# A change to a kernel

A Trainium2 kernel in raw Bass. Each change is traced through the code before it is run; then its result is given, and at the end why.

## The inputs

From the reference program:

~~~python
D_MODEL = 1024
BATCH = 1
SEQ = 256
DEPTH = 1
A_HEADS = 4
A_HEAD_DIM = 128
A_WIDTH = A_HEADS * A_HEAD_DIM
A_CHUNK = 128
B_WIDTH = 512
B_KERNEL = 31
C_HEADS = 8
C_NOPE = 64
C_ROPE = 32
C_QK_DIM = C_NOPE + C_ROPE
C_VDIM = 64
C_Q_RANK = 384
C_KV_RANK = 256
Q_BLOCK = 128
ROPE_THETA = 10000.0
N_BRANCHES = 3
N_EXPERTS = 16
EXPERT_FF = 1536
CAPACITY_FACTOR = 2
EPS = 1e-6
IN_SIZES = (
    A_WIDTH,
    A_WIDTH,
    A_WIDTH,
    A_WIDTH,
    4 * A_HEADS,
    2 * B_WIDTH,
    C_Q_RANK,
    C_KV_RANK,
    C_ROPE,
    N_BRANCHES * D_MODEL,
)
IN_WIDTH = int(sum(IN_SIZES))
IN_OFFSETS = tuple(int(o) for o in np.cumsum(IN_SIZES)[:-1])
DEPTH_2 = 2
N_A = DEPTH_2 // 2
N_B = DEPTH_2 - N_A
CHUNK = 128
D_GATE = D_MODEL
N_GROUPS = 8
GROUP_DIM = D_GATE // N_GROUPS
N_HEADS = 8
HEAD_DIM = 64
V_DIM = 2 * HEAD_DIM
QK_WIDTH = N_HEADS * 2 * HEAD_DIM
V_WIDTH = N_HEADS * V_DIM
D_FF = int(math.ceil(8 * D_MODEL / 3 / 256) * 256)
_drawn_inputs = setup_inputs
def setup_inputs(seed=0):
    out = dict(first_inputs(seed))
    for name, value in second_inputs(seed + 1).items():
        if name != "x":
            out[name + "_2"] = value
    return out
def setup_inputs(seed=0):
    import zlib
    import numpy as np
    out = dict(_drawn_inputs(seed))
    spreads = {}
    factors = {'a_norm_g': 25.452,
     'conv_ln_g': 19.686,
     'conv_ln_b': 19.896,
     'cq_norm_g': 8.0,
     'ckv_norm_g': 8.0,
     'q_norm_g': 8.0,
     'k_norm_g': 5.775,
     'a_v_norm_2': 66.96,
     'b_norm_2': 11.618,
     'b_lambda_2': 6.084,
     'b_subln_2': 95.764,
     'conv_b': 3.9,
     'ffn_norm_g': 8.0,
     'a_b_sp_2': 23.208,
     'ffn_norm_2': 3.753,
     'a_norm_2': 6.074,
     'kv_norm_2': 2.894}
    for name, (base, spread) in spreads.items():
        noise = np.random.default_rng([zlib.crc32(name.encode()), seed]).standard_normal(out[name].shape)
        drawn = base * np.exp(spread * noise) if base else spread * noise
        out[name] = __import__('jax').numpy.asarray(drawn.astype(out[name].dtype))
    for name, factor in factors.items():
        out[name] = (out[name] * factor).astype(out[name].dtype)
    return out
~~~

## The kernel

This version passes the check below. Parts that the changes do not touch are left out, as marked.

~~~python
import math
from contextlib import ExitStack
import concourse.bass as bass
from concourse import mybir
F32 = mybir.dt.float32
F32R = mybir.dt.float32r
ALU = mybir.AluOpType
ACT = mybir.ActivationFunctionType
AX = mybir.AxisListType
P = 128
SEQ = 256
T = SEQ // P
# ... lines 13 to 24 left out
N_EXP, E_FF = 16, 1536
# ... lines 26 to 63 left out
class Stream:
    def __init__(self, ctx, nc, name, ring, hi_bufs, lo_bufs, width=2048):
        self.width = width
        self.ring, self.slots, self.hi_bufs, self.lo_bufs = ring, ring.shape[1], hi_bufs, lo_bufs
        self.hi = self.lo = None
        self.landed = [ctx.enter_context(nc.semaphore(f"{name}_landed{i}")) for i in range(self.slots)]
# ... lines 70 to 72 left out
        self.used = ctx.enter_context(nc.semaphore(f"{name}_used"))
        self.pieces, self.pitch, self.arrive, self.lows = [], [], [], []
        self.n_pool = self.n_dve = 0
        self.slot_sum = [0] * self.slots
# ... lines 77 to 79 left out
    def add(self, pieces, by_dve=False, pitch=None):
# ... lines 81 to 83 left out
        self.slot_sum[g % self.slots] += 16 * len(pieces)
        self.arrive.append(self.slot_sum[g % self.slots])
        if by_dve:
# ... lines 87 to 94 left out
    def load(self, sp, g):
        if g >= self.slots:
            sp.wait_ge(*self.lows[g - self.slots])
        for off, nk, n, src in self.pieces[g]:
            if self.pitch[g] is None:
                dst = self.ring[:, g % self.slots, off:off + nk * n].rearrange("p (k n) -> p k n", n=n)
            else:
                dst = self.ring[:, g % self.slots, 0:nk * self.pitch[g]].rearrange("p (k n) -> p k n", k=nk)[:, :, off:off + n]
            sp.dma_start(dst, src).then_inc(self.landed[g % self.slots], 16)
    def split_hi(self, act, g):
# ... lines 105 to 107 left out
        act.wait_ge(self.landed[g % self.slots], self.arrive[g])
        if g >= self.hi_bufs:
            act.wait_ge(self.used, g - self.hi_bufs + 1)
        act.activation(self.hi[:, g % self.hi_bufs, 0:n], self.ring[:, g % self.slots, 0:n],
                       ACT.Copy).then_inc(self.hi_ready, 1)
    def split_lo(self, eng, g):
# ... lines 114 to 117 left out
        if g >= self.lo_bufs and self.lo_bufs < self.hi_bufs:
            eng.wait_ge(self.used, g - self.lo_bufs + 1)
        eng.tensor_tensor(self.lo[:, g % self.lo_bufs, 0:n], self.ring[:, g % self.slots, 0:n],
# ... lines 121 to 130 left out
def dense_granule(pe, st, g, outs, hi, lo, k0, n, first, last, turned=None, part=None):
# ... lines 132 to 136 left out
    for k in range(begin, end):
        if turned is not None:
            pe.wait_ge(turned[0], turned[1][k0 + k])
        for t in range(T):
            mm = three_products(pe, outs[t], hi[:, k0 + k, t * P:(t + 1) * P], lo[:, k0 + k, t * P:(t + 1) * P],
                                whi[:, k, :], wlo[:, k, :], first and k == 0, last and k == nk - 1)
    if end == nk:
        mm.then_inc(st.used, 1)
# ... lines 145 to 188 left out
def mixer(nc, m, I):
    with ExitStack() as ctx:
        def sb(name, shape, dt=F32):
            return ctx.enter_context(nc.sbuf_tensor("sb_" + name, shape, dt))
        def sem(name):
            return ctx.enter_context(nc.semaphore(name))
        ring = m.mid[:, :].rearrange("p (s n) -> p s n", s=6)
        st = Stream(ctx, nc, "mix", ring[:, :, :], 5, 5, GRAN)
# ... lines 197 to 231 left out
        n_gran = len(st.pieces)
        used_up = [0]
        def early(*shape):
# ... lines 235 to 237 left out
            view = m.ring[:, used_up[0]:used_up[0] + n]
# ... lines 239 to 243 left out
        def late_room(*shape):
# ... lines 245 to 247 left out
            view = m.ring2[0:shape[0], used2[0]:used2[0] + n]
# ... lines 249 to 255 left out
        assert used2[0] == SLOT
# ... lines 257 to 330 left out
        m.mixer_sems = range(st.landed[0].num, x1_ready.num + 1)
        slots = [(name, i) for name in order for i in range(len(blocks[name]))]
        slots.sort(key=lambda s: blocks[s[0]][s[1]][0])
        at_slot = {s: g for g, s in enumerate(slots)}
        assert [blocks[name][i][0] for name, i in slots] == list(range(n_gran))
        first_parts = {g: [] for g in range(n_gran)}
        second_parts = {g: [] for g in range(n_gran)}
# ... lines 338 to 380 left out
        for g, (name, i) in enumerate(slots):
# ... lines 382 to 386 left out
            for _ in range(0 if g < HALF0 else 2 if g % 3 == 0 and not crowded & {w for w, _ in first_parts[g] + second_parts[g]} else 1):
                if half_taps[0] or half_taps[1]:
                    ahead = g < HALF1 or len(half_taps[0]) >= len(half_taps[1])
                    taps.append(half_taps[0 if half_taps[0] and ahead else 1].pop(0))
# ... lines 391 to 394 left out
            if g + LOOK < n_gran:
# ... lines 396 to 403 left out
        by_dve = {f"y{b}{h}" for b in "abc" for h in range(2)} | {"out0", "out1"}
        evac_at, na, nd = {}, 0, 0
        for name in order:
            if name in by_dve:
# ... lines 408 to 428 left out
        def _(sp):
            sp.dma_start(m.x[:, :, :], I["x"][0].rearrange("(t p) d -> p t d", p=P)).then_inc(x_in, 16)
            for g in range(n_gran):
                st.load(sp, g)
                if g == n_gran - 2:
# ... lines 434 to 437 left out
            for i in range(1, EARLY):
                if i == RING:
                    sp.wait_ge(yblo, 4)
                elif i == RING + 1:
                    sp.wait_ge(merged_ready, 2)
                elif i == RING + 3:
                    sp.wait_ge(*st.lows[max(g for g in range(n_gran) if g % st.slots < st.slots // 2)])
                load_expert(sp, m, I, 0, i)
            sp.wait_ge(*st.lows[max(g for g in range(n_gran) if g % st.slots >= st.slots // 2)])
            load_group(sp, m, I, 0, 0)
        @block.scalar
        def _(act):
            first = P + 8
            act.dma_start(m.consts[:, 0:first], I["c_consts"][:, 0:first]).then_inc(const_in, 16)
            act.dma_start(m.cols[:, :], I["v_cols"]).then_inc(const_in, 16)
            act.dma_start(m.consts[:, first:], I["c_consts"][:, first:]).then_inc(rows_in, 16)
# ... lines 454 to 469 left out
            for what, v in steps:
                if what == "split":
                    st.split_hi(act, v)
                elif what == "evac" and v not in by_dve:
                    b = zbanks(v)
                    n = blocks[v][0][3]
                    act.wait_ge(st.used, last_gran(v) + 1)
# ... lines 477 to 598 left out
                elif what == "b5":
                    act.wait_ge(st.used, last_gran("gt5") + 1)
# ... lines 601 to 825 left out
        def _(dve):
# ... lines 827 to 859 left out
            for what, v in steps:
                if what == "split":
                    st.split_lo(dve, v)
                elif what == "evac" and v in ("u0", "u1"):
                    b, j = zbanks(v), int(v[1])
                    dve.wait_ge(st.used, last_gran(v) + 1)
# ... lines 866 to 876 left out
                elif what == "evac" and v in by_dve:
                    b = zbanks(v)
                    dve.wait_ge(st.used, last_gran(v) + 1)
# ... lines 880 to 1102 left out
                                             m.half[:, 0:1].to_broadcast([P, T * C_HEADS]), ALU.pow)
                    if a == 0:
                        link(ins)
                        ins = pool.tensor_scalar(hscl[:, :, :], hrs[:, 0, :, :], float(C_QK) ** -0.5, None, ALU.mult)
                    ins.then_inc(hrs_ready, 1)
                elif what == "m4":
                    pool.wait_ge(hsum_ready, T * (v + 1))
                    link(pool.tensor_scalar(hst[:, 1, :], hst[:, 0, :], 1.0 / A_DIM, EPS, ALU.mult, ALU.add))
                    pool.tensor_tensor(hst[:, 2, :], hst[:, 1, :], m.half[:, 0:T], ALU.pow).then_inc(hrstd_ready, 1)
                elif what == "b2":
                    pool.wait_ge(bvar_ready, 1)
                    link(pool.tensor_scalar(bvar[:, :], bmv[:, :, 1], EPS, None, ALU.add))
                    pool.tensor_tensor(brstd[:, :], bvar[:, :], m.half[:, 0:T], ALU.pow).then_inc(brstd_ready, 1)
            pool.wait_ge(m.sumsq_ready, 2 * T)
            link(pool.tensor_tensor(m.sumsq[:, :], m.sumsq2[:, 0, :], m.sumsq2[:, 1, :], ALU.add))
            norm_pool(pool, m, 1)
FJ = E_FF // (P // CAP)
FB = FJ // P
GK = 2
SLOT = GK * E_FF
RING, RING2, MID = 4, 3, 2
NGU = 8
# ... lines 1125 to 1130 stand in the diff
def expert_unit(m, u):
    if u == SPARE:
        return m.spare[:, :]
    if u < RING:
        room = m.ring
    elif u < RING + RING2:
        room, u = m.ring2, u - RING
    elif u < RING + RING2 + MID:
        room, u = m.mid, u - RING - RING2
    else:
        room, u = m.e_ring, u - RING - RING2 - MID
    return room[:, u * SLOT:(u + 1) * SLOT]
def load_expert(sp, m, I, e, i, unit=None):
    w = I["w_e_gate"] if i < 4 else I["w_e_up"]
# ... lines 1145 to 1150 stand in the diff
    sp.dma_start(expert_unit(m, NGU)[:, b0 * D:(b0 + nb) * D], src[:, 0, :]).then_inc(m.e_landed[NGU + i], 16)
    dst = m.e_ring[:, 0:3 * SLOT].rearrange("p (j n) -> p j n", j=3)[:, :, b0 * D:(b0 + nb) * D]
    sp.dma_start(dst, src[:, 1:, :]).then_inc(m.e_landed[NGU + i], 16)
def load_group(sp, m, I, e, j):
    src = I["w_e_down"][0, e, :, :].rearrange("(j p b) n -> p j (b n)", b=FB, p=P)[:, j, :]
    sp.dma_start(expert_unit(m, NGU + j), src).then_inc(m.e_landed[NGU + j // JP], 16)
def experts(nc, m, I, st):
    with ExitStack() as ctx:
        def sb(name, shape, dt=F32):
            return ctx.enter_context(nc.sbuf_tensor("sb_" + name, shape, dt))
        def sem(name):
            return ctx.enter_context(nc.semaphore(name))
        ps = m.ps
        J = P // CAP
        ACC = (0, 1, 2, 3)
        GATE, UP, DOWN = 4, 5, (6, 7)
        LAST = N_EXP - 1
        xgT = sb("xgT", [P, DC, N_EXP * CAP])
        late = m.rows[:, 0:CAP]
        smx, ssum = sb("smx", [P, 2, T]), sb("ssum", [P, 2, T])
        aff = sb("aff", [P, T, N_EXP])
        work, sel, rank = (m.xs[0:N_EXP, 1, i * SEQ:(i + 1) * SEQ] for i in range(3))
# ... lines 1173 to 1180 left out
        xgs = m.consts[:, at:at + DC * CAP].rearrange("p (k c) -> p k c", k=DC)
        hotgs, sg, hs, hT, gs, ysb = m.hotgs, m.sg, m.sg, m.hT, m.gs, m.ysb
        late_in = sem("late_in")
        landed = m.e_landed
        smx_ready, exp_ready, aff_ready, affT_ps, rank_ready, rank_ps, hot0_ready, first_ps, hot_ready, hotg_ready, xn_ready = (
            sem(s) for s in ("smx_ready", "exp_ready", "aff_ready", "affT_ps", "rank_ready", "rank_ps", "hot0_ready", "first_ps",
                             "hot_ready", "hotg_ready", "xn_ready"))
        dve_step = sem("e_dve_step")
        gather_ps, xg_act, xg_dve = sem("gather_ps"), sem("xg_act"), sem("xg_dve")
        used, xgs_ready, hotgs_ready, g_ps, gs_ready, sg_ready, h_ready, hT_ps, hT_ready, y0_ps, y_act, y_dve, scattered = (
            sem(s) for s in ("e_used", "xgs_ready", "hotgs_ready", "g_ps", "gs_ready", "sg_ready", "h_ready", "hT_ps", "hT_ready",
                             "y0_ps", "y_act", "y_dve", "scattered"))
        gain = col(m, "ffn_pk")
        def by_rows(x):
            return x.rearrange("p (q k) -> p k q", k=DC)
        block = ctx.enter_context(nc.Block())
        @block.sync
        def _(sp):
            def load(e, i):
                sp.wait_ge(used, e * NS + (i + 1 - NS))
                if i < NGU:
                    load_expert(sp, m, I, e, i)
# ... lines 1203 to 1208 stand in the diff
                load_group(sp, m, I, 0, j)
            load_expert(sp, m, I, 1, 0, SPARE)
            sp.sem_clear(m.mixer_sems)
# ... lines 1212 to 1221 stand in the diff
        @block.scalar
        def _(act):
            act.wait_ge(smx_ready, 1)
            for t in range(T):
                ins = act.activation(aff[:, t, :], ps[:, LOGIT, t * N_EXP:(t + 1) * N_EXP], ACT.Exp,
                                     bias=smx[:, 1, t:t + 1], scale=m.rstd[:, t:t + 1], accum_out=ssum[:, 0, t:t + 1])
            ins.then_inc(exp_ready, 1)
            for t in range(T):
                act.activation(xn[:, :, t, :], by_rows(m.x[:, t, :]), ACT.Copy, scale=m.rstd[:, t:t + 1]).then_inc(xn_ready, 1)
            def hidden(e):
                act.wait_ge(used, e * NS + 4)
                act.activation(sg[:, :], ps[:, GATE, 0:FJ], ACT.Silu).then_inc(sg_ready, 1)
            def out(e):
                act.wait_ge(g_ps, e + 1)
                act.activation(gs, ps[:, UP, 0:SEQ], ACT.Copy).then_inc(gs_ready, 1)
                act.wait_ge(y0_ps, e + 1)
                act.activation(ysb[:, 0:BANK], ps[:, DOWN[0], :], ACT.Copy).then_inc(y_act, 1)
            hidden(0)
            out(0)
            for n in range(0, DC, 2):
                c = turns[n]
                act.wait_ge(gather_ps, n + 1)
                act.activation(xgT[:, c, CAP:], ps[:, DOWN[n % 2], CAP:], ACT.Copy, scale=gain[:, c:c + 1]).then_inc(xg_act, 1)
            with act.Fori(1, LAST) as e:
                hidden(e)
                out(e)
            hidden(LAST)
        @block.tensor
        def _(pe):
            def start_sum(t, h):
                pe.matmul(ps[:, ACC[2 * t + h], :], m.ident, m.x[:, t, h * BANK:(h + 1) * BANK], start=True, stop=True)
            start_sum(1, 0)
            pe.wait_ge(aff_ready, T)
            for t in range(T):
                mm = pe.transpose(ps[0:N_EXP, AFF, t * P:(t + 1) * P], aff[:, t, :], m.ident)
            mm.then_inc(affT_ps, 1)
            for t, h in ((1, 1), (0, 0), (0, 1)):
                start_sum(t, h)
            for h in range(WARM):
                pe.matmul(ps[:, GATE, :], m.ident, m.x[:, 0, 0:BANK], start=True, stop=True)
            pe.wait_ge(rank_ready, 1)
            for t in range(T):
                mm = pe.transpose(ps[:, RANK, t * N_EXP:(t + 1) * N_EXP], rank[:, t * P:(t + 1) * P], m.ident[0:N_EXP, 0:N_EXP])
            mm.then_inc(rank_ps, 1)
            pe.wait_ge(hot0_ready, 1)
            pe.wait_ge(xn_ready, T)
            for c in range(DC):
                for t in range(T):
                    mm = pe.matmul(ps[:, FIRST, c * CAP:(c + 1) * CAP], xn[:, c, t, :], hot0[:, t, :],
                                   start=t == 0, stop=t == T - 1)
            mm.then_inc(first_ps, 1)
            def scatter(h):
                for t in range(T):
# ... lines 1275 to 1285 stand in the diff
                            mm = pe.matmul(ps[j * CAP:(j + 1) * CAP, GATE if i < 4 else UP, 0:FJ], xgs[:, k, :],
                                           rows[:, q * E_FF + j * FJ:q * E_FF + (j + 1) * FJ],
                                           start=k == 0, stop=k == DC - 1)
                    mm.then_inc(used, 1)
            def out(e):
                pe.wait_ge(h_ready, e + 1)
                for b in range(FB):
                    mm = pe.transpose(ps[:, GATE, b * P:(b + 1) * P], hs[:, :].rearrange("c (p b) -> c b p", b=FB)[:, b, :], m.ident)
                mm.then_inc(hT_ps, 1)
                pe.wait_ge(hotgs_ready, e + 1)
                for t in range(T):
                    mm = pe.transpose(ps[:, UP, t * P:(t + 1) * P], hotgs[:, t, :, :].rearrange("p j c -> p (j c)"), m.ident)
                mm.then_inc(g_ps, 1)
                pe.wait_ge(hT_ready, e + 1)
                for i in range(NGU, NS):
                    pe.wait_ge(landed[i], e * (16 * JP) + 16 * JP)
                    for h in range(2):
                        for b in range(FB):
                            for q in range(JP):
                                j = (i - NGU) * JP + q
                                mm = pe.matmul(ps[j * CAP:(j + 1) * CAP, DOWN[h], :], hT[:, b, j * CAP:(j + 1) * CAP],
                                               expert_unit(m, NGU + j)[:, b * D + h * BANK:b * D + (h + 1) * BANK],
                                               start=b == 0, stop=b == FB - 1)
                        if i == NS - 1 and h == 0:
                            mm.then_inc(y0_ps, 1)
                    mm.then_inc(used, 1)
                pe.wait_ge(gs_ready, e + 1)
                pe.wait_ge(y_act, e + 1)
                scatter(0)
                pe.wait_ge(y_dve, e + 1)
                scatter(1)
            hidden(0)
            out(0)
            pe.wait_ge(hot_ready, 1)
            for n, c in enumerate(turns):
                if n >= 2:
                    pe.wait_ge((xg_act, xg_dve)[n % 2], n // 2)
                for t in range(T):
                    mm = pe.matmul(ps[:, DOWN[n % 2], CAP:], xn[:, c, t, :],
                                   hot[:, t, 1:, :].rearrange("p e c -> p (e c)"), start=t == 0, stop=t == T - 1)
                mm.then_inc(gather_ps, 1)
            pe.wait_ge(xg_act, DC // 2)
            pe.wait_ge(xg_dve, DC // 2)
# ... lines 1329 to 1337 stand in the diff
            def link(ins):
                n_step[0] += 1
                ins.then_inc(dve_step, 1)
                dve.wait_ge(dve_step, n_step[0])
            dve.wait_ge(m.rstd_ready, 2)
            link(dve.tensor_reduce(smx[:, 0, :], ps[:, LOGIT, 0:T * N_EXP].rearrange("p (t e) -> p t e", t=T), AX.X, ALU.max))
            dve.scalar_tensor_tensor(smx[:, 1, :], smx[:, 0, :], -1.0, m.rstd[:, :], ALU.mult, ALU.mult).then_inc(smx_ready, 1)
            dve.wait_ge(exp_ready, 1)
            link(dve.reciprocal(ssum[:, 1, :], ssum[:, 0, :]))
            for t in range(T):
                dve.tensor_scalar(aff[:, t, :], aff[:, t, :], ssum[:, 1, t:t + 1], None, ALU.mult).then_inc(aff_ready, 1)
            dve.wait_ge(affT_ps, 1)
            src = ps[0:N_EXP, AFF, 0:SEQ]
            for r in range(CAP // 8):
                link(dve.max(top8[:, r, :], src))
                link(dve.match_replace(work[:, :], top8[:, r, :], src, -1.0))
                src = work[:, :]
            link(dve.tensor_scalar(sel[:, :], work[:, :], -1.0, None, ALU.is_equal))
            link(dve.tensor_tensor_scan(rank[:, :], one, sel[:, :], 0.0, ALU.mult, ALU.add))
            dve.tensor_tensor(rank[:, :], rank[:, :], sel[:, :], ALU.mult).then_inc(rank_ready, 1)
            dve.wait_ge(rank_ps, 1)
            dve.wait_ge(late_in, 16)
            ranks = [ps[:, RANK, t * N_EXP:(t + 1) * N_EXP] for t in range(T)]
# ... lines 1361 to 1375 left out
            def hidden(e):
                dve.wait_ge(sg_ready, e + 1)
                dve.wait_ge(used, e * NS + NGU)
                dve.tensor_tensor(hs[:, :], ps[:, UP, 0:FJ], sg[:, :], ALU.mult).then_inc(h_ready, 1)
            def out(e):
                dve.wait_ge(hT_ps, e + 1)
                dve.tensor_copy(hT[:, :, :].rearrange("p b c -> p (b c)"), ps[:, GATE, 0:FJ]).then_inc(hT_ready, 1)
                dve.wait_ge(used, e * NS + NS)
                dve.tensor_copy(ysb[:, BANK:], ps[:, DOWN[1], :]).then_inc(y_dve, 1)
            hidden(0)
# ... lines 1386 to 1390 left out
            with dve.Fori(1, LAST) as e:
                hidden(e)
                out(e)
            hidden(LAST)
        @block.gpsimd
        def _(pool):
# ... lines 1397 to 1399 left out
            def take_next(e):
                pool.wait_ge(used, e * NS + NGU)
                pool.tensor_copy(xgs[:, :, :], xgT[:, :, bass.ds((e + 1) * CAP, CAP)]).then_inc(xgs_ready, 1)
                pool.wait_ge(g_ps, e + 1)
                take_hot(e + 1)
            pool.wait_ge(hotg_ready, T)
            take_hot(0)
            pool.wait_ge(xg_act, DC // 2)
            pool.wait_ge(xg_dve, DC // 2)
            with pool.Fori(0, N_EXP - 1) as e:
                take_next(e)
FW = 256
FN = D_FF // FW
FC = FW // P
def second_stream(m, ctx, nc, I):
    st = Stream(ctx, nc, "net", m.ring[:, :].rearrange("p (s n) -> p s n", n=2048), 3, 3)
    at = {}
    def dense(name, w, n0, by_dve=()):
        at[name] = [st.add([(0, 4, BANK, chunks(w, k, 4, n0, BANK))], k in by_dve) for k in (0, 4)]
    def ffn(l):
        gu, down = I["ffn_w_gu_2"][l], I["ffn_w_down_2"][l]
        at[f"ffn{l}"] = len(st.pieces)
# ... lines 1422 to 1428 stand in the diff
                st.add([(0, FC, D, chunks(down, (b - 1) * FC, FC, 0, D))], by_dve=True)
        st.add([(0, FC, D, chunks(down, (FN - 1) * FC, FC, 0, D))], by_dve=True)
    at["v0"] = [st.add([(0, 2, BANK, chunks(I["a_w_in_2"][0], k, 2, D, BANK))], True) for k in range(0, DC, 2)]
    for name, n0 in (("v1", D + BANK), ("u0", 0), ("u1", BANK)):
        dense(name, I["a_w_in_2"][0], n0, by_dve=(0, 4) if name[0] == "v" else ())
    for h in range(2):
        dense(f"go{h}", I["a_w_out_2"][0], h * BANK)
    ffn(0)
    for h in range(2):
        for name, w, n0 in (("q", I["b_w_q_2"][0], 0), ("k", I["kv_w_2"], 0), ("w", I["kv_w_2"], D)):
            dense(f"{name}{h}", w, n0 + h * BANK, by_dve=(0, 4) if name + str(h) == "q0" or h == 1 and name != "q" else ())
    at["o0"], at["o1"] = [], []
    for k in (0, 4):
        for h in range(2):
            at[f"o{h}"].append(st.add([(0, 4, BANK, chunks(I["b_w_o_2"][0], k, 4, h * BANK, BANK))], by_dve=True))
    ffn(1)
    return st, at
def add_to_x(dve, m, st, at, name, banks, h, done=None):
    dve.wait_ge(st.used, at[name][-1] + 1)
    for t in range(T):
        dst = m.x[:, t, h * BANK:(h + 1) * BANK]
        ins = dve.tensor_tensor(dst, m.ps[:, banks[t], :], dst, ALU.add)
    if done is not None:
        ins.then_inc(done, 1)
def gmlp(nc, m, I, st, at, use):
    with ExitStack() as ctx:
        def sb(name, shape, dt=F32):
            return ctx.enter_context(nc.sbuf_tensor("sb_" + name, shape, dt))
        def sem(name):
            return ctx.enter_context(nc.semaphore(name))
        ps = m.ps
        def room(u, n=0):
            return expert_unit(m, u)[:, n:n + 2 * D]
        ut, vt = (room(u).rearrange("p (t d) -> p t d", t=T) for u in (NGU + 1, NGU + 2))
        wsp = room(NGU - 1)[:, 0:D].rearrange("p (q s) -> p q s", q=G_GROUPS)
        gain = room(NGU - 1)[:, D:]
        bst, bmv, bvar, brs = sb("g_bst", [P, T, 2, 6]), sb("g_bmv", [P, T, 2]), sb("g_bvar", [P, T]), sb("g_brs", [P, T])
        tmp = room(NGU + 3).rearrange("p (q t d) -> p q t d", q=G_GROUPS, t=T)
# ... lines 1467 to 1477 left out
        LAST = N_EXP - 1
        order = ["v0", "v1", "u0", "u1"]
        first = at["v0"][0]
        last = at["go1"][-1]
        look = 2
# ... lines 1483 to 1487 left out
        def _(sp):
            for g in range(st.slots):
                st.load(sp, g)
            sp.dma_start(wsp[:, :, :], I["w_spT"]).then_inc(wsp_in, 16)
            sp.dma_start(gain[:, :], I["a_v_norm_2"][0].partition_broadcast(P)).then_inc(gain_in, 16)
            for g in range(first + st.slots, last + 1 + st.slots):
                st.load(sp, g)
        @block.scalar
        def _(act):
# ... lines 1497 to 1504 left out
            st.split_hi(act, first)
            for h in range(2):
                act.wait_ge(sum_ps, T * h + 1)
                act.activation(m.x[:, 0, h * BANK:(h + 1) * BANK], ps[:, h, :], ACT.Copy).then_inc(x_act, 1)
                if h == 0:
                    st.split_hi(act, first + 1)
            norm_hi_act(act, m, use, NB, m.xhi, col(m, "gmlp"), xhi_ready, 0, range(4))
            st.split_hi(act, first + 2)
            norm_hi_act(act, m, use, NB, m.xhi, col(m, "gmlp"), xhi_ready, 0, range(4, DC))
            st.split_hi(act, first + 3)
# ... lines 1515 to 1517 left out
            st.split_hi(act, first + 4)
            st.split_hi(act, first + 5)
            for i, name in enumerate(order):
                if i >= 1:
                    for g in at[name]:
                        st.split_hi(act, g + look)
# ... lines 1524 to 1527 left out
                act.wait_ge(st.used, at[name][-1] + 1)
# ... lines 1529 to 1531 left out
            for i, g in enumerate(at["go0"] + at["go1"]):
                if i == 1:
                    high_half(1)
                if g + look <= last + 1:
                    st.split_hi(act, g + look)
        @block.gpsimd
        def _(pool):
# ... lines 1539 to 1542 left out
            for i, name in enumerate(order + ["go0", "go1"]):
                for g in at[name] if i else []:
                    if g + look <= last + 1:
                        st.split_lo(pool, g + look)
# ... lines 1547 to 1552 left out
        def _(pe):
# ... lines 1554 to 1560 left out
            for i, (rows, idle) in enumerate((((0, 1), 6), ((2,), 1))):
                for _ in range(idle):
                    pe.matmul(ps[:, GATE, :], m.ident, m.x[:, 0, 0:BANK], start=True, stop=True)
                pe.wait_ge(m.e_landed[NGU + i], (LAST + 1) * 32)
                for h in range(2):
                    for b in rows:
                        for j in range(J):
                            mm = pe.matmul(ps[j * CAP:(j + 1) * CAP, DOWN[h], :], m.hT[:, b, j * CAP:(j + 1) * CAP],
                                           expert_unit(m, NGU + j)[:, b * D + h * BANK:b * D + (h + 1) * BANK],
# ... lines 1570 to 1624 left out
        def _(dve):
# ... lines 1626 to 1634 left out
            st.split_lo(dve, first)
# ... lines 1636 to 1638 left out
            for g, some in ((1, range(4)), (2, range(4, DC))):
                norm_lo_dve(dve, m, use, NB, m.xhi, m.xlo, col(m, "gmlp"), xhi_ready, xlo_ready, 0, some)
                st.split_lo(dve, first + g)
            for g in range(3, 6):
                st.split_lo(dve, first + g)
# ... lines 1644 to 1678 left out
def swiglu(nc, m, I, st, at, l, use, final=False):
    with ExitStack() as ctx:
        def sb(name, shape, dt=F32):
            return ctx.enter_context(nc.sbuf_tensor(f"sb_f{l}_" + name, shape, dt))
        def sem(name):
            return ctx.enter_context(nc.semaphore(f"f{l}_" + name))
# ... lines 1685 to 1689 left out
            sem(s) for s in ("xhi_ready", "xlo_ready", "silu_ready", "ft_ready", "turn_ps", "ahi_ready", "alo_ready",
                             "sums_ready", "x_ready"))
        g0 = at[f"ffn{l}"]
        n_gran = 3 * FN
        gain = col(m, f"ffn{l}")
        ACC = (0, 1, 2, 3)
        NB = list(ACC)
        ROUND, BLOCKS = 6, 2
        TURNS = (FN - 3) // BLOCKS
        look = 2
        def gu_banks(b):
            return (6, 7) if b == 1 else (4, 5)
        def turn_bank(b):
            return 0 if b == 0 else 6
        def shift(it, n):
            return 0 if isinstance(it, int) and it == 0 else it * n
        def w_hi(act, i, it):
            g = g0 + i
            n = st.size(g)
            act.wait_ge(st.landed[g % st.slots], shift(it, 16 * len(st.pieces[g])) + st.arrive[g])
            act.wait_ge(st.used, shift(it, ROUND) + (g - st.hi_bufs + 1))
            act.activation(st.hi[:, g % st.hi_bufs, 0:n], st.ring[:, g % st.slots, 0:n], ACT.Copy).then_inc(st.hi_ready, 1)
# ... lines 1712 to 1718 stand in the diff
            eng.wait_ge(st.hi_ready, shift(it, ROUND) + (g + 1))
            eng.tensor_tensor(st.lo[:, g % st.hi_bufs, 0:n], st.ring[:, g % st.slots, 0:n],
                              st.hi[:, g % st.hi_bufs, 0:n].bitcast(F32), ALU.subtract).then_inc(st.lows[g][0], 1)
        def lo_done(eng, i, it):
            s, n = st.lows[g0 + i]
            eng.wait_ge(s, shift(it, 2 * BLOCKS if by_dve(i) else BLOCKS) + n)
        def gu_index(b):
            return 0 if b == 0 else 2 + 3 * (b - 1)
        def down_index(b):
            return 4 + 3 * b if b < FN - 1 else n_gran - 1
        block = ctx.enter_context(nc.Block())
        @block.sync
        def _(sp):
            def load(i, it):
                g = g0 + i
                lo_done(sp, i - st.slots, it)
                for off, nk, n, src in pieces(i, it):
                    dst = st.ring[:, g % st.slots, off:off + nk * n].rearrange("p (k n) -> p k n", n=n)
                    sp.dma_start(dst, src).then_inc(st.landed[g % st.slots], 16)
            def pieces(i, it):
                if is_down(i):
                    b = (i - 2) // 3
                    src = I["ffn_w_down_2"][l, bass.ds(it * (BLOCKS * FW) + b * FW, FW), :].rearrange("(k p) n -> p k n", p=P)
                    return [(0, FC, D, src)]
                b, k = 1 + (i - 2) // 3, 4 * ((i - 2) % 3)
# ... lines 1744 to 1755 stand in the diff
            if final:
                sp.dma_start(m.final_gain[:, :], I["final_norm_2"].partition_broadcast(P)).then_inc(m.gain_in, 16)
# ... lines 1758 to 1768 stand in the diff
                        st.split_hi(act, g0 + n_gran)
                    if r == 1:
                        act.wait_ge(st.used, shift(it, ROUND) + (g0 + i + 2))
                        for t in range(T):
                            act.activation(sg[:, t, :], ps[:, gu_banks(b)[t], 0:FW], ACT.Silu, scale=m.rstd[:, t:t + 1]).then_inc(silu_ready, 1)
                act.wait_ge(turn_ps, shift(it, BLOCKS) + (b + 1))
                hi = zhi if b == FN - 1 else ahi
                act.activation(hi[:, :, :].rearrange("p c s -> p (c s)"), ps[:, turn_bank(b), :], ACT.Copy).then_inc(ahi_ready, 1)
            act.wait_ge(m.rstd_ready, use + 1)
            for b in range(2):
                part(b, 0)
            with act.Fori(0, TURNS) as it:
                for b in range(2, 2 + BLOCKS):
                    part(b, it)
            part(FN - 1, 0)
            st.split_hi(act, g0 + n_gran + 1)
            if final:
                act.wait_ge(x_ready, T)
                norm_act(act, m, use + 1, range(1))
# ... lines 1788 to 1796 stand in the diff
                        w_lo(pool, 2 + look + r, it)
            for i in range(2 + look + ROUND * TURNS, n_gran):
                if not by_dve(i):
                    w_lo(pool, i, 0)
            for g in range(g0 + n_gran, min(g0 + n_gran + look, len(st.pieces))):
                if st.lows[g][0] is st.lo_pool:
                    st.split_lo(pool, g)
            if final:
                norm_pool_tile(pool, m, use + 1, 0)
        @block.tensor
        def _(pe):
            turn_tokens(pe, m, m.x, NB)
            def gate_up(b, it, js=(0, 1)):
                for j in js:
                    i = gu_index(b) + j
                    lo_done(pe, i, it)
                    whi, wlo = [x[:, (g0 + i) % st.hi_bufs, :].rearrange("p (a k n) -> p k a n", a=2, n=FW) for x in (st.hi, st.lo)]
                    for k in range(4):
                        c = 4 * j + k
                        if b == 0:
                            pe.wait_ge(xlo_ready, c + 1)
                        for t in range(T):
                            mm = three_products(pe, ps[:, gu_banks(b)[t], :], m.xhi[:, c, t * P:(t + 1) * P], m.xlo[:, c, t * P:(t + 1) * P],
                                                whi[:, k, :, :], wlo[:, k, :, :], c == 0, c == DC - 1)
                    mm.then_inc(st.used, 1)
            def down(b, it):
# ... lines 1823 to 1837 left out
                        if b == FN - 1 and 2 * t + h < 3:
                            mm.then_inc(sums_ready, 1)
                mm.then_inc(st.used, 1)
            def turn(b, it):
                pe.wait_ge(ft_ready, shift(it, T * BLOCKS) + T * (b + 1))
                for c in range(FC):
                    for t in range(T):
                        mm = pe.transpose(ps[:, turn_bank(b), c * SEQ + t * P:c * SEQ + (t + 1) * P], ft[:, t, c * P:(c + 1) * P], m.ident)
                mm.then_inc(turn_ps, 1)
            gate_up(0, 0)
            gate_up(1, 0, (0,))
            turn(0, 0)
            gate_up(1, 0, (1,))
            down(0, 0)
            turn(1, 0)
            with pe.Fori(0, TURNS) as it:
                for b in range(2, 2 + BLOCKS):
                    gate_up(b, it)
                    down(b - 1, it)
                    turn(b, it)
            gate_up(FN - 1, 0)
            down(FN - 2, 0)
            down(FN - 1, 0)
# ... lines 1861 to 1870 stand in the diff
                for t in range(T):
                    dve.wait_ge(silu_ready, shift(it, T * BLOCKS) + (T * b + t + 1))
                    dve.scalar_tensor_tensor(ft[:, t, :], ps[:, gu_banks(b)[t], FW:], m.rstd[:, t:t + 1], sg[:, t, :], ALU.mult,
                                             ALU.mult).then_inc(ft_ready, 1)
                for j in ahead:
                    if not is_down(j):
                        w_lo(dve, j, it)
                dve.wait_ge(ahi_ready, shift(it, BLOCKS) + (b + 1))
                hi, lo = (zhi, zlo) if b == FN - 1 else (ahi, alo)
                dve.tensor_tensor(lo[:, :, :].rearrange("p c s -> p (c s)"), ps[:, turn_bank(b), :],
                                  hi[:, :, :].rearrange("p c s -> p (c s)").bitcast(F32), ALU.subtract).then_inc(alo_ready, 1)
            dve.wait_ge(m.rstd_ready, use + 1)
            for b in range(2):
                part(b, 0)
            with dve.Fori(0, TURNS) as it:
                for b in range(2, 2 + BLOCKS):
                    part(b, it)
            part(FN - 1, 0)
            for g in range(g0 + n_gran, min(g0 + n_gran + look, len(st.pieces))):
                if st.lows[g][0] is st.lo_dve:
                    st.split_lo(dve, g)
            for t in range(T):
                for h in range(2):
                    if 2 * t + h < 3:
                        dve.wait_ge(sums_ready, 2 * t + h + 1)
                    else:
                        dve.wait_ge(st.used, g0 + n_gran)
                    dst = m.x[:, t, h * BANK:(h + 1) * BANK]
                    dve.tensor_tensor(dst, ps[:, ACC[2 * t + h], :], dst, ALU.add).then_inc(x_ready, 1)
def diff_attention(nc, m, I, st, at, use):
    with ExitStack() as ctx:
        def sb(name, shape, dt=F32):
            return ctx.enter_context(nc.sbuf_tensor("sb_" + name, shape, dt))
        def sem(name):
            return ctx.enter_context(nc.semaphore(name))
# ... lines 1906 to 1924 left out
        ost, on = sb("d_ost", [P, 3, T]), mid(T, D_V)
# ... lines 1926 to 1937 left out
        first, last = at["q0"][0], at["o1"][-1]
        look = 2
        NB = [4, 5, 6, 7]
        QK, S, AO = 4, (5, 6), 7
# ... lines 1942 to 1952 left out
        def _(sp):
            sp.dma_start(dist[:, :], I["c_late"][:, 0:3 * P]).then_inc(dist_in, 16)
            sp.dma_start(lam_in_[:, :], I["v_lam"]).then_inc(lam_in, 16)
            for g in range(first + st.slots, last + 1 + st.slots):
                st.load(sp, g)
        @block.scalar
        def _(act):
            def evac(name):
                act.wait_ge(st.used, at[name][-1] + 1)
# ... lines 1962 to 1970 left out
            st.split_hi(act, first + look)
# ... lines 1972 to 1974 left out
            for name in order[:3]:
                for g in at[name]:
                    if g > first:
                        st.split_hi(act, g + look)
# ... lines 1979 to 1981 left out
            for s in range(D_HEADS + 1):
# ... lines 1983 to 1992 left out
                for g in splits[s] if s >= 1 else splits[0][:1]:
                    st.split_hi(act, first + g)
# ... lines 1995 to 2008 left out
                else:
                    st.split_hi(act, first + splits[0][1])
        @block.gpsimd
        def _(pool):
# ... lines 2013 to 2021 left out
            st.split_lo(pool, first + look)
            norm_pool(pool, m, use)
            for g in range(first + 1, at["w0"][-1] + 1):
                st.split_lo(pool, g + look)
# ... lines 2026 to 2097 left out
        def _(dve):
# ... lines 2099 to 2120 left out
            st.split_lo(dve, first + splits[0][0])
            for s in range(D_HEADS + 1):
# ... lines 2123 to 2150 left out
                for g in splits[s] if s >= 1 else splits[0][1:]:
                    st.split_lo(dve, first + g)
# ... lines 2153 to 2179 left out
def program(nc, I, out):
    m = Shared()
    with ExitStack() as ctx:
        def sb(name, shape, dt=F32):
            return ctx.enter_context(nc.sbuf_tensor("sb_" + name, shape, dt))
        def sem(name):
            return ctx.enter_context(nc.semaphore(name))
# ... lines 2187 to 2195 left out
        m.ring = sb("ring", [P, RING * SLOT])
        m.e_landed = [sem(f"e_landed{i}") for i in range(NS)]
        m.mid = sb("mid", [P, MID * SLOT])
        st, at = second_stream(m, ctx, nc, I)
        with ExitStack() as late:
            def room(name, *shape):
                return late.enter_context(nc.sbuf_tensor("sb_" + name, [P, *shape], F32, side="right"))
            with ExitStack() as first:
                m.ring2 = first.enter_context(nc.sbuf_tensor("sb_ring2", [P, RING2 * SLOT], F32))
                mixer(nc, m, I)
                m.spare = first.enter_context(nc.sbuf_tensor("sb_spare", [P, SLOT], F32))
                m.e_ring = room("e_ring", (SPARE - RING - RING2 - MID) * SLOT)
                m.hotgs, m.sg, m.hT = room("hotgs", T, P // CAP, CAP), room("sg", FJ), room("hT", FB, P)
# ... lines 2209 to 2217 left out
        swiglu(nc, m, I, st, at, 1, 5, final=True)
        final_norm(nc, m, I, out, 6)
_INS = ["x", "w_in", "w_a_out", "w_b_out", "w_uq", "w_ukv", "w_c_out", "w_out", "w_router", "w_e_gate", "w_e_up",
# ... lines 2221 to 2267 left out
    I = {n: nc.dram_tensor(n, a.shape, mybir.dt.from_np(a.dtype), kind="ExternalInput").ap() for n, a in arrays.items()}
# ... lines 2269 to 2271 left out
~~~

## The check

Each version is built for the chip and then run in the instruction-level simulator with its race detector on. The run must end, and the outputs must be finite and agree with the reference within bounds. A version can fail by a data race, a semaphore race, a deadlock, NaN or inf, wrong values, a read of memory that it has not written, or a refusal by the build. The simulator fills memory that was never written with NaN and refuses most reads of bytes that still belong to an earlier tile.

## Change 1, to the kernel above

~~~diff
--- before.py
+++ after.py
@@ -1125,6 +1125,7 @@
 EARLY = NGU
 JP = 2
 NS = NGU + (P // CAP) // JP
+PAIRS = (0, 2, 4)
 SPARE = NGU + P // CAP
 LOGIT, AFF, RANK, FIRST = 0, 6, 7, 5
 WARM = 4
@@ -1145,6 +1146,12 @@
     r = (i % 4) * SLOT
     src = w[0, e, :, :].rearrange("(p k) n -> p (k n)", p=P)[:, r:r + SLOT]
     sp.dma_start(expert_unit(m, i if unit is None else unit), src).then_inc(m.e_landed[i], 16)
+def load_pair(sp, m, I, e, i):
+    w = I["w_e_gate"] if i < 4 else I["w_e_up"]
+    r = (i % 4) * SLOT
+    src = w[0, e, :, :].rearrange("(p k) n -> p (k n)", p=P)[:, r:r + 2 * SLOT]
+    room, u = (m.ring, i) if i < RING else (m.ring2, i - RING)
+    sp.dma_start(room[:, u * SLOT:(u + 2) * SLOT], src).then_inc(m.e_landed[i], 16)
 def load_last_rows(sp, m, I, e, i):
     b0, nb = ((0, FB - 1), (FB - 1, 1))[i]
     src = I["w_e_down"][0, e, :, :].rearrange("(j p b) n -> p j (b n)", b=FB, p=P)[:, :, b0 * D:(b0 + nb) * D]
@@ -1203,6 +1210,12 @@
                 else:
                     for j in range((i - NGU) * JP, (i - NGU + 1) * JP):
                         load_group(sp, m, I, e, j)
+            def load_gate_up(e):
+                for i in PAIRS:
+                    sp.wait_ge(used, e * NS + (i + 2 - NS))
+                    load_pair(sp, m, I, e, i)
+                for i in range(len(PAIRS) * 2, NGU):
+                    load(e, i)
             load_group(sp, m, I, 0, 1)
             sp.dma_start(late[:, :], I["c_late"][:, 3 * P:]).then_inc(late_in, 16)
             for j in range(2, J):
@@ -1212,10 +1225,10 @@
             for i in range(1, NS):
                 load(1, i)
             with sp.Fori(2, LAST) as e:
-                for i in range(NS):
+                load_gate_up(e)
+                for i in range(NGU, NS):
                     load(e, i)
-            for i in range(NGU):
-                load(LAST, i)
+            load_gate_up(LAST)
             sp.wait_ge(used, LAST * NS)
             for i in range(2):
                 load_last_rows(sp, m, I, LAST, i)
@@ -1275,11 +1288,12 @@
                     mm = pe.matmul(ps[:, ACC[2 * t + h], :], gs[:, t * P:(t + 1) * P], ysb[:, h * BANK:(h + 1) * BANK],
                                    start=False, stop=True, skip_group_check=True)
                 mm.then_inc(scattered, 1)
-            def hidden(e, first=0):
+            def hidden(e, first=0, pairs=()):
                 pe.wait_ge(xgs_ready, e + 1)
                 for i in range(NGU):
                     rows = expert_unit(m, i if i else first)
-                    pe.wait_ge(landed[i], e * 16 + 16)
+                    if i - 1 not in pairs:
+                        pe.wait_ge(landed[i], e * 16 + 16)
                     for q in range(GK):
                         k = (i % 4) * GK + q
                         for j in range(J):
@@ -1329,9 +1343,9 @@
             hidden(1, SPARE)
             out(1)
             with pe.Fori(2, LAST) as e:
-                hidden(e)
+                hidden(e, pairs=PAIRS)
                 out(e)
-            hidden(LAST)
+            hidden(LAST, pairs=PAIRS)
         @block.vector
         def _(dve):
             n_step = [0]
@@ -1422,7 +1436,7 @@
         def gate_up(b):
             for k in (0, 4):
                 st.add([(0, 4, FW, chunks(gu, k, 4, b * FW, FW)), (4 * FW, 4, FW, chunks(gu, k, 4, D_FF + b * FW, FW))],
-                       by_dve=k == 4 or l == 1 and b == 0)
+                       by_dve=k == 4 or b == 1 or l == 1 and b == 0)
         for b in range(FN):
             gate_up(b)
             if b >= 1:
@@ -1712,7 +1726,7 @@
         def is_down(i):
             return i >= 2 and (i - 2) % 3 == 2 or i == n_gran - 1
         def by_dve(i):
-            return is_down(i) or (i == 1 if i < 2 else (i - 2) % 3 == 1)
+            return is_down(i) or (i >= 1 if i < 3 else (i - 2) % 3 == 1)
         def w_lo(eng, i, it):
             g = g0 + i
             n = st.size(g)
@@ -1744,12 +1758,12 @@
                 rows = I["ffn_w_gu_2"][l, k * P:(k + 4) * P, :]
                 return [(a * 4 * FW, 4, FW, rows[:, bass.ds(it * (BLOCKS * FW) + (a * D_FF + b * FW), FW)]
                          .rearrange("(k p) n -> p k n", p=P)) for a in range(2)]
-            for i in range(st.slots, 2 + ROUND):
+            for i in range(st.slots, 3 + ROUND):
                 st.load(sp, g0 + i)
             with sp.Fori(0, TURNS - 1) as it:
                 for r in range(ROUND):
-                    load(2 + ROUND + r, it)
-            for i in range(2 + ROUND * TURNS, n_gran):
+                    load(3 + ROUND + r, it)
+            for i in range(3 + ROUND * TURNS, n_gran):
                 st.load(sp, g0 + i)
             for g in range(g0 + n_gran, min(g0 + n_gran + st.slots, len(st.pieces))):
                 st.load(sp, g)
@@ -1758,11 +1772,12 @@
         @block.scalar
         def _(act):
             norm_hi_act(act, m, use, NB, m.xhi, gain, xhi_ready, 0)
-            w_hi(act, 1, 0)
+            for i in range(1, 1 + look):
+                w_hi(act, i, 0)
             norm_act(act, m, use)
             def part(b, it):
                 i = gu_index(b)
-                for r in range(3 if b else 2):
+                for r in range(0 if b else 1, 3 if b else 2):
                     if i + r + look < n_gran:
                         w_hi(act, i + r + look, it)
                     else:
@@ -1788,9 +1803,6 @@
         @block.gpsimd
         def _(pool):
             norm_pool(pool, m, use)
-            for i in range(2, 2 + look):
-                if not by_dve(i):
-                    w_lo(pool, i, 0)
             with pool.Fori(0, TURNS) as it:
                 for r in range(ROUND):
                     if not by_dve(2 + look + r):
@@ -1861,10 +1873,11 @@
         @block.vector
         def _(dve):
             norm_lo_dve(dve, m, use, NB, m.xhi, m.xlo, gain, xhi_ready, xlo_ready, 0)
-            w_lo(dve, 1, 0)
+            for i in range(1, 2 + look):
+                w_lo(dve, i, 0)
             def part(b, it):
                 i = gu_index(b)
-                ahead = [i + r + look for r in range(3 if b else 2) if i + r + look < n_gran and by_dve(i + r + look)]
+                ahead = [i + r + look for r in range(3 if b else 0) if i + r + look < n_gran and by_dve(i + r + look)]
                 for j in ahead:
                     if is_down(j):
                         w_lo(dve, j, it)
~~~

### Trace

1. The hunks in order.
- `PAIRS = (0, 2, 4)` is a new constant.
- `load_pair` is one DMA over two adjacent expert units, with `+16` on `e_landed[i]`.
- `load_gate_up(e)` loads three pairs, then units 6 and 7. It replaces the single loads for e = 2..14 and for LAST.
- PE `hidden` takes `pairs` and skips the waits on `landed[1]`, `[3]` and `[5]`.
- `second_stream` gives both pieces of `b == 1` to the vector engine. The local `by_dve` makes i = 2 True.
- SP static loads run to `3 + ROUND`; the loop starts at 9; the tail starts at 27.
- Scalar does `w_hi` 1 and 2 before `norm_act`; part(0) starts at r = 1.
- Pool loses its early `w_lo(2)`. Vector does `w_lo` 1, 2, 3 up front, and part(0) has an empty `ahead`.

2. Shapes of the pair. SLOT = 2·1536 = 3072. The source "(p k) n -> p (k n)" with 1024 rows has 8·1536 = 12288 elements per partition. i=0 takes 0:6144, i=2 takes 6144:12288, and i=4 takes `w_e_up` 0:6144. The destinations are `m.ring` 0:6144, `m.ring` 6144:12288 and `m.ring2` 0:6144. `expert_unit` puts units 0–3 in `m.ring` and 4–5 at ring2 slots 0 and 1, the same bytes. Unit 6 is ring2 slot 2 and unit 7 is in `m.mid`, so no pair crosses a room. Both sides are 128 partitions of one contiguous 24 KiB run, far below the 65,535-descriptor limit in the Trainium skill (DMA: Bandwidth & Descriptors). Legal.

3. Does the pair wait long enough before overwriting? CAP = 32, so J = 4 and NS = 8 + 2 = 10. The wait is `used >= e*NS + (i + 2 - NS)`. At e=2, i=0 it is 12: expert 1 has used items 0 and 1. Unit 0 itself was last read in expert 0, because `hidden(1, SPARE)` takes item 0 from the spare; unit 1 was read by item 1 of expert 1, count 12. At e=2, i=4 it is 16, items 4 and 5 done. At e=8, i=2 it is 74 = 70 + 4. At LAST, i=4 it is 146 = 140 + 6. Each wait covers the second unit also. Closed by `mm.then_inc(used, 1)` on the last matmul of each item; the Trainium skill (TensorE) has matmuls completing in program order.

4. Does PE read a second unit before it lands? `landed[0]` gets 16 from expert 0, 16 from expert 1, and at e=2 the pair brings it to 48. PE waits `e * 16 + 16` = 48 at i=0, then reads unit 1 under the same full count. At LAST it waits 256, after 16 increments. For i=6, i−1 = 5 is not in PAIRS, so it waits; for i=7, 6 is not in PAIRS; for i=0, −1 is not. Semaphores 1, 3 and 5 stop at 32, and expert 1 uses `pairs=()`, which waits exactly 32. The later printed waits in `gmlp` use `NGU + i` only. Two pair DMAs cannot be in flight on one semaphore, since the next waits on `used`. Closed.

5. Can the wider wait deadlock? SP for expert e waits on items of e−1 only; all loads for e−1 stand ahead of it in SP order, and items 8 and 9 for e follow with waits 10e−1 and 10e (at LAST, with the one wait 10e). PE needs nothing from e to finish e−1. No cycle.

6. Stream classes. D_FF = 2816, FN = 11, n_gran = 33, and TURNS = 4. Order: b0 → i=0,1; b1 → 2,3; down0 → 4; b2 → 5,6; down1 → 7. The added flags give vector 1,2,3,4,6,7,9,10 and pool 5,8,11. The local test gives 1 and 2 by `i >= 1`, 3 by (1 % 3 == 1), 4 down, and 5 False. They agree. For i=0 with l=1 the local test says False while the stream says vector, but the only possible index 0 is static: the previous phase splits it, and `lo_done(pe, 0, 0)` takes the pair from `st.lows` with shift 0.

7. Do shifted waits still match? Class repetition with period 6 now starts at 3: item 2 is vector, item 8 pool. The printed pool loop runs over 4..9 (5 and 8); PE's loop uses 5, 6, 8, 9 and downs 7, 10. SP needs care: m.ring has 12288/2048 = 6 slots, and the old loop called `lo_done` on 2..7. The new loop loads 9..14 and tests 3..8. Item 3 → 9 has vector increments 4, 6, 7, 9: four, equal to `2 * BLOCKS`. Item 5 → 11 has pool 8, 11: two, equal to BLOCKS. Middle trip it=1, i=9: load 15, wait on the count of 9, correct. The start at 3 resolves the question.

8. Sources in the SP loop. i=9: b = 1 + 7//3 = 3, k = 4; `gu_index(3)` = 8, so 9 is its second half. i=10: down b=2. i=11: b=4, k=0. i=13: down b=3. i=14: b=5, k=0. Last trip it=2 reaches 26; column start 2·512 + 5·256 = 2304, end 2560, within 2816. The tail loads 27..32, the static part 6, 7, 8. Every granule is loaded once.

9. Scalar order: `w_hi` 1, 2; part(0) r=1 gives 3; part(1) gives 4, 5, 6; part(2) starts at 7. No duplicate, so `hi_ready` counts hold. `w_hi(2)` waits `used >= g0`, granule g0−1 of the previous phase, and a landing that phase's SP loads issued (to `last + slots`, or `g0 + n_gran + slots`). `norm_act` behind it cannot be its prerequisite.

10. Vector order: `w_lo` 1, 2, 3, then part(1) j=4 and 6, part(2) 7 and 9. That is the stream's vector order, each once. Does `w_lo(3)` deadlock before `rstd_ready`? It needs `w_hi(3)`, which needs scalar past `rstd_ready` and `used >= g0+1`. PE's item 0 needs xlo (already issued by vector) and lo(0). In the printed bodies `rstd_ready` rests on `norm_act` and `norm_pool`, with no later vector step. PE item 1 needs lo(1), item 2 needs lo(2), both earlier. `turn(0)` needs ft, issued after `w_lo(3)`, and `w_hi(3)` does not need the turn. No cycle.

11. Buffer reuse: lo(3) sits in buffer (g0+3) % 3, that of g0. `w_hi(3)` waits for g0 used, and `w_lo` waits `hi_ready >= g0+4`, so the read is over. lo(2) follows `used >= g0` likewise.

12. Did pool's `w_lo(2)` after `norm_pool` order something else? PE's item 2 may now write banks 6 and 7 before rstd is ready. The transposes use banks 0–3, and the b=0 products already wrote 4 and 5 before rstd. `norm_act`'s body is left out, so a scratch in banks 6 or 7 cannot be excluded; no printed line shows one. Bank 6's turn use starts with `turn(1)`, after ft of b=1.

13. Weighing. No fault was found. The riskiest new access is the SP overwrite of the ring slots under shifted counts, closed by the loop start `3 + ROUND`; the unwaited reads of units 1, 3 and 5 close on `landed[i]` of the pair. What remains is the unseen norm scratch. The forecast is a pass.

Verdict before the run: it passes the check (chance of passing: 90 in 100).

### Result

The version passed the check. It also gave the right result on a Trainium2 chip.

## Why change 1 passed

A near version failed with a data race:

~~~text
RaceCondition: Single-core race (core 0)
WRITE(sb_ring) without proper synchronization with prior op READ(sb_ring) which is Pool instruction #79, but this WRITE is only synchronized with Pool instructions through #78. The current op is SDMA packets on HWDGE queue of SP (qSPDynamicHW) engines 0,1,2,3,4,5,6,7,8,9,10,11,12,13,14,15 (#286 on engine 0).
Prior Instruction I-4864 :  PL TensorTensor wait:S[net_hi_ready]>=R[Pool_tmp_4861] out=[dt.float32r@net_wlo_set+2048:[[6144, 128], [1, 2048]]] in=[dt.float32@sb_ring_set+8192:[[12288, 128], [1, 2048]], dt.float32@net_whi_set+2048:[[6144, 128], [1, 2048]]] op=AluOpType.subtract  update:S[net_lo_pool]++1
[cut]
~~~

From that version to this one:

~~~diff
--- before.py
+++ after.py
@@ -1759,10 +1759,10 @@
                 return [(a * 4 * FW, 4, FW, rows[:, bass.ds(it * (BLOCKS * FW) + (a * D_FF + b * FW), FW)]
                          .rearrange("(k p) n -> p k n", p=P)) for a in range(2)]
-            for i in range(st.slots, 2 + ROUND):
+            for i in range(st.slots, 3 + ROUND):
                 st.load(sp, g0 + i)
             with sp.Fori(0, TURNS - 1) as it:
                 for r in range(ROUND):
-                    load(2 + ROUND + r, it)
-            for i in range(2 + ROUND * TURNS, n_gran):
+                    load(3 + ROUND + r, it)
+            for i in range(3 + ROUND * TURNS, n_gran):
                 st.load(sp, g0 + i)
             for g in range(g0 + n_gran, min(g0 + n_gran + st.slots, len(st.pieces))):
~~~

The ring slots in `swiglu` were the easiest place to break. SP reloads slot `g % st.slots` after `lo_done(sp, i - st.slots, it)`, which takes the semaphore of item i−6 and adds 4 per trip for a vector item or 2 for a pool item. This needs the item's class to repeat every six items. The change makes item 2 a vector item while items 8, 14 and 20 stay with pool. `load(3 + ROUND + r, it)` tests items 3 to 8, which do repeat; item 2 is tested statically, by `st.load` of item 8.

The near version kept `load(2 + ROUND + r, it)`. On trip 1 it reloads item 14 after item 2's vector count plus 4, which is item 7's count. Nothing there waits for pool's subtract of item 8. The message fits: the Pool read of `sb_ring_set+8192` is ring slot 4 and `net_whi_set+2048` is hi buffer 1. With g0 = 14 for the first ffn, item 8 is granule 22, and 22 % 6 = 4, 22 % 3 = 1. The read is likely item 8's; item 14 shares both buffers. The rule comes from code and message: the awaited count must cover the slot's last reader.

For the pairs, `used` covers both units, and the wait on `landed[i]` for the full 16 covers both landings.

The trace in hindsight. Step 7 decided it: "item 2 is vector, item 8 pool", answered by "The start at 3 resolves the question". Its counts hold: vector 4, 6, 7, 9 and pool 8, 11. The near run confirms that hazard.

Step 9 is false in one alternative: "or `g0 + n_gran + slots`". In stream order each ffn follows `go1` or `o1`, so both preceding phases load to `last + st.slots`, which is g0 + 5; items 1 and 2 are covered anyway.

Steps 10 and 12 rested on the left-out norm bodies. The passes settle the doubt of step 12 about scratch in banks 6 or 7 for the simulator run, and the right chip result agrees.

To carry over. When work moves between engines around a software-pipelined loop, check that every index whose wait is shifted per trip has the same owner, and the same increments per trip, as the items it stands for; move the loop start where the first item differs.
